# A change to a kernel

A Trainium2 kernel in raw Bass. Each change is traced through the code before it is run; then its result is given, and at the end why.

## The inputs

From the reference program:

~~~python
D_MODEL = 1024
BATCH = 1
SEQ = 128
DEPTH = 1
DEC_BATCH = 1
DEC_SEQ = 1024
PAST_LEN = 128
GRID_W = 64
HEAD_DIM = 64
ATTN_WIDTH = D_MODEL // 2
N_HEADS = ATTN_WIDTH // HEAD_DIM
N_KV_HEADS = max(N_HEADS // 4, 1)
Q_PER_KV = N_HEADS // N_KV_HEADS
KV_WIDTH = N_KV_HEADS * HEAD_DIM
CONV_WIDTH = D_MODEL - ATTN_WIDTH
CONV_K = 3
WINDOW = 128
BLOCK = 128
ROPE_BASE = 10000.0
AXIS_DIM = HEAD_DIM // 2
N_FREQ = AXIS_DIM // 2
N_GROUPS = 4
EXPERTS_PER_GROUP = 8
N_EXPERTS = N_GROUPS * EXPERTS_PER_GROUP
TOP_K = 2
D_EXPERT = D_MODEL // 4
IN_WIDTH = ATTN_WIDTH + 2 * KV_WIDTH + 3 * CONV_WIDTH
EPS = 1e-6
NEG = -1e30
SCALE = HEAD_DIM ** -0.5
kernel_name = "hybrid_swa_shortconv_hmoe_diffusion_step"
_drawn_inputs = setup_inputs
def setup_inputs(seed: int = 0) -> dict:
    key = jax.random.key(seed)
    ks = jax.random.split(key, 32)
    f32 = jnp.float32
    def nrm(k, shape, scale):
        return jax.random.normal(k, shape, f32) * scale
    L, D = DEPTH, D_MODEL
    return {
        "x_prompt": nrm(ks[0], (BATCH, SEQ, D), 1.0),
        "x_sample": nrm(ks[1], (DEC_BATCH, DEC_SEQ, D), 1.0),
        "cache_k": nrm(ks[2], (DEC_BATCH, DEPTH, PAST_LEN, N_KV_HEADS, HEAD_DIM), 1.0),
        "cache_v": nrm(ks[3], (DEC_BATCH, DEPTH, PAST_LEN, N_KV_HEADS, HEAD_DIM), 1.0),
        "c": nrm(ks[4], (DEC_BATCH, D), 1.0),
        "c_ctx": nrm(ks[5], (D,), 1.0),
        "w_mod": nrm(ks[6], (L, D, 6 * D), 0.5 * D ** -0.5),
        "b_mod": nrm(ks[7], (L, 6 * D), 0.02),
        "norm1_g": 1.0 + nrm(ks[8], (L, D), 0.02),
        "w_in": nrm(ks[9], (L, D, IN_WIDTH), D ** -0.5),
        "conv_w": nrm(ks[10], (L, CONV_K, CONV_WIDTH), CONV_K ** -0.5),
        "conv_b": nrm(ks[11], (L, CONV_WIDTH), 0.02),
        "sink": nrm(ks[12], (L, N_HEADS), 0.5),
        "attn_out_g": 1.0 + nrm(ks[13], (L, ATTN_WIDTH), 0.02),
        "conv_out_g": 1.0 + nrm(ks[14], (L, CONV_WIDTH), 0.02),
        "w_o": nrm(ks[15], (L, ATTN_WIDTH + CONV_WIDTH, D), (ATTN_WIDTH + CONV_WIDTH) ** -0.5),
        "norm2_g": 1.0 + nrm(ks[16], (L, D), 0.02),
        "w_coarse": nrm(ks[17], (L, D, N_GROUPS), D ** -0.5),
        "b_coarse": nrm(ks[18], (L, N_GROUPS), 0.01),
        "w_fine": nrm(ks[19], (L, D, N_EXPERTS), D ** -0.5),
        "b_fine": nrm(ks[20], (L, N_EXPERTS), 0.01),
        "w_gate": nrm(ks[21], (L, N_EXPERTS, D, D_EXPERT), D ** -0.5),
        "w_up": nrm(ks[22], (L, N_EXPERTS, D, D_EXPERT), D ** -0.5),
        "w_down": nrm(ks[23], (L, N_EXPERTS, D_EXPERT, D), D_EXPERT ** -0.5),
        "final_g": 1.0 + nrm(ks[24], (D,), 0.02),
    }
def setup_inputs(seed=0):
    import zlib
    import numpy as np
    out = dict(_drawn_inputs(seed))
    spreads = {}
    factors = {'norm1_g': 3.063,
     'conv_b': 8.0,
     'sink': 64.0,
     'attn_out_g': 8.0,
     'conv_out_g': 5.815,
     'norm2_g': 3.738,
     'b_coarse': 6.193,
     'b_fine': 8.0,
     'final_g': 8.106,
     'cache_k': 8.0,
     'cache_v': 8.0}
    for name, (base, spread) in spreads.items():
        noise = np.random.default_rng([zlib.crc32(name.encode()), seed]).standard_normal(out[name].shape)
        drawn = base * np.exp(spread * noise) if base else spread * noise
        out[name] = __import__('jax').numpy.asarray(drawn.astype(out[name].dtype))
    for name, factor in factors.items():
        out[name] = (out[name] * factor).astype(out[name].dtype)
    return out
~~~

## The kernel

This version passes the check below. Parts that the changes do not touch are left out, as marked.

~~~python
import concourse.bass as bass
from concourse import mybir
from contextlib import ExitStack
import numpy as np
P = 128
D = 1024
KD = D // P
N_LAT, N_CTX = 1024, 128
T = N_LAT + N_CTX
NT = T // P
NB = N_LAT // P
HD = 64
KV = 2
QG = 4
H = KV * QG
# ... lines 16 to 21 left out
IN_CHUNKS = 3 * CG + QG + 2
# ... lines 23 to 30 left out
def build(nc, a):
# ... lines 32 to 61 left out
    with root:
# ... lines 63 to 69 left out
        before = sb("before", [P, P])
# ... lines 71 to 92 left out
        with ExitStack() as same:
# ... lines 94 to 99 left out
            pT1 = sb3("pT1", [P, 4, KV, QG, P])
            wo_raw = [sb3(f"wo_raw{i}", [P, D]) for i in range(2)]
            pT = [sb3("pT0", [P, 4, KV, QG, P]), pT1]
            sb3("wo_g_room", [P, D])
            sb3("inv_row_room", [P, QG * P])
# ... lines 105 to 195 left out
        qT = cat[:, 0:QG, :]
        with ExitStack() as st:
# ... lines 198 to 253 left out
            NBLK = NT
            NSTEP = NBLK * QG
            def key_blocks(b):
                return [b] if b == NB else [t for t in range(b - 1, b + 2) if 0 <= t < NB]
            def chunks_of(b):
                return 1 if b == NB else 1 + len(key_blocks(b))
            def mask_of(b):
                first = 0 if 0 < b < NB else 4 * P
                return band[:, first:first + chunks_of(b) * P]
# ... lines 263 to 334 left out
            def att_gpsimd(pool):
# ... lines 336 to 381 left out
                def normalise(m, v):
                    b, slot, q = m // QG, 2 * (m % QG) + v, 2 * m + v
                    wide = chunks_of(b) * P
# ... lines 385 to 388 left out
                for s in range(NSTEP):
                    normalise(s, 0)
                    normalise(s, 1)
                    if s < QG * KD:
                        if s % QG == 1:
                            gain_rows(s // QG)
                        if s % QG >= 2:
                            low_rows(s // QG, s % QG - 2)
            def att_scalar(act):
# ... lines 398 to 509 left out
                def weigh(m, v):
                    b, slot, q = m // QG, 2 * (m % QG) + v, 2 * m + v
                    wide = chunks_of(b) * P
# ... lines 513 to 518 left out
                def take(m):
                    b, j, n = m // QG, m % QG, chunks_of(m // QG)
                    act.wait_ge(s_pT, 2 * m + 1)
                    if m == QG:
                        act.wait_ge(s_rope, 6)
                        act.wait_ge(s_kvout, 32)
                    if b >= 2:
                        act.wait_ge(s_pv, b - 1)
                    act.activation(pT[b % 2][:, 0:n, 0, j, :], PS[:, 4, 0:n * P].rearrange(
                        "p (c q) -> p c q", q=P), ACT.Copy).then_inc(s_pTs[0], 1)
# ... lines 529 to 532 left out
                for s in range(NSTEP + 2):
                    if s >= 2:
                        take(s - 2)
                    if s < NSTEP:
                        weigh(s, 0)
                        weigh(s, 1)
                    if s % QG == (1 if s < QG else 0) and s // QG < KD:
                        wo_high(s // QG)
                    if s == NSTEP - QG:
                        act.wait_ge(s_o, 1)
                        act.activation(cat_hi[0][:], tile(cat, 0), ACT.Copy).then_inc(s_chi, 1)
                    if s == NSTEP - 2:
                        act.wait_ge(s_wolo, 2 * KD)
                        act.activation(csq[:], tile(cat, 0), ACT.Square).then_inc(s_csq, 1)
                    if s == NSTEP - 1:
                        act.activation(unread[:], eps_col[:], ACT.Sqrt)
            def att_vector(dve):
# ... lines 550 to 681 left out
                for n in range(2, NCONV):
# ... lines 683 to 691 left out
                    if n % 3 == 2:
# ... lines 693 to 708 left out
                        gated(n % 2, cat[:, QG + g, :], y_sb[:])
                turn = chain
                chain.eng = dve
                def rope(i, c, dst):
                    dve.wait_ge(s_raw, c + 1)
                    turn.link(dve.tensor_tensor(work[1][:, 0:N_LAT], work[0][:, 0:N_LAT],
                                                cosT, ALU.mult))
                    dve.wait_ge(s_rot, i + 1)
                    turn.link(dve.tensor_tensor(
                        work[2][:, 0:N_LAT].rearrange("p (a n) -> p a n", a=2),
                        PS[:, 6:8, :], sinT.rearrange("p (a n) -> p a n", a=2), ALU.mult))
                    turn.link(dve.tensor_copy(dst[:, N_LAT:T], work[0][:, N_LAT:T]))
                    dve.tensor_tensor(dst[:, 0:N_LAT], work[1][:, 0:N_LAT],
                                      work[2][:, 0:N_LAT], ALU.add).then_inc(s_rope, 1)
                def rope_half(h):
                    cols = slice(h * 512, h * 512 + 512)
                    dst = qT[:, 3, :]
                    dve.wait_ge(s_raw, 6)
                    turn.link(dve.tensor_tensor(work[1][:, cols], work[0][:, cols], cosT[:, cols],
                                                ALU.mult))
                    dve.wait_ge(s_rot, 5)
                    turn.link(dve.tensor_tensor(work[2][:, cols], PS[:, 6 + h, :], sinT[:, cols],
                                                ALU.mult))
                    if h:
                        turn.link(dve.tensor_copy(dst[:, N_LAT:T], work[0][:, N_LAT:T]))
                    dve.tensor_tensor(dst[:, cols], work[1][:, cols], work[2][:, cols], ALU.add
                                      ).then_inc(s_rope, 1)
                def turned_values(part):
                    dve.wait_ge(s_turned, part + 2)
                    first, nb = 4 * part, V_PARTS[part]
                    src = PS[:, 7 - part % 2, 0:nb * P].rearrange("p (b n) -> p b n", n=P)
                    dve.tensor_copy(v_nat[:, first:first + nb, :], src).then_inc(s_nat, 1)
                low(13)
                keep_pair(2)
                add_rows(6, 0)
                add_rows(6, 1)
                low(14)
                add_rows(7, 0)
                dve.wait_ge(s_table, 48)
                rope(0, 0, kT)
                dve.wait_ge(s_turned, 1)
                dve.tensor_copy(nat[:, 0:P], PS[:, 6, 0:P]).then_inc(s_nat, 1)
                dve.tensor_copy(ckT[:], PS[:, 6, P:2 * P]).then_inc(s_nat, 1)
                low(15)
                add_rows(7, 1)
                turned_values(0)
                turned_values(1)
                low(16)
                turned_values(2)
                rope(1, 2, qT[:, 0, :])
                low(17)
                keep_pair(3)
                rope(2, 3, qT[:, 1, :])
                dve.wait_ge(s_modrows, 64)
                dve.wait_ge(s_sink, 32)
                dve.tensor_scalar(neg_sink[:], neg_sink[:], -1.0, None, ALU.mult
                                  ).then_inc(s_sinkcol, 1)
                dve.wait_ge(s_sinkcol, 1)
                dve.tensor_copy(scores[:, :, 0:1], neg_sink[:].unsqueeze(2)
                                ).then_inc(s_sinkcol, 1)
                dve.wait_ge(s_sinkcol, 2)
                rope(3, 4, qT[:, 2, :])
                def negate(m, v):
                    b, slot, q = m // QG, 2 * (m % QG) + v, 2 * m + v
                    wide = chunks_of(b) * P
                    dve.wait_ge(s_score, 2 * m + 2)
                    if b:
                        dve.wait_ge(s_exp, q - H + 1)
                    dve.tensor_tensor_reduce(
                        out=scores[:, slot, 1:wide + 1], in0=PS[:, 2 * (m % 2) + v, 0:wide],
                        in1=mask_of(b), scale=-SCALE, scalar=neg_sink[:, slot:slot + 1],
                        op0=ALU.add, op1=ALU.min,
                        accum_out=neg_max[:, slot:slot + 1]).then_inc(s_masked, 1)
                def take(m):
                    b, j, n = m // QG, m % QG, chunks_of(m // QG)
                    dve.wait_ge(s_pT, 2 * m + 2)
                    if m == QG:
                        dve.wait_ge(s_kvout, 32)
                    if b >= 2:
                        dve.wait_ge(s_pv, b - 1)
                    dve.tensor_copy(pT[b % 2][:, 0:n, 1, j, :], PS[:, 5, 0:n * P].rearrange(
                        "p (c q) -> p c q", q=P)).then_inc(s_pTs[1], 1)
                def invert(m):
                    b, first = m // QG, 2 * (m % QG)
                    dve.wait_ge(s_exp, 2 * m + 2)
                    dve.reciprocal(inv[:, b % 2, first:first + 2],
                                   total[:, b % 2, first:first + 2]).then_inc(s_inv, 1)
                def out(b):
                    dve.wait_ge(s_pv, b + 1)
# ... lines 798 to 818 stand in the diff
                    pe.wait_ge(s_xn, t + 1)
                    if EARLY > t >= 2:
                        pe.wait_ge(s_keptd if t % 2 else s_kept, t // 2)
                    if t > EARLY:
                        pe.wait_ge(s_kept if t % 2 else s_keptd, (t + 1) // 2)
                    cols = xn[t % 2][:].rearrange("p (q k) -> p k q", k=KD)
                    for k in range(KD):
                        last = pe.transpose(
                            PS[:, turn_banks(t)[k // 4], (k % 4) * P:(k % 4 + 1) * P],
                            cols[:, k, :], ident[:])
                    last.then_inc(s_xT, 1)
                def mod_sum(s, bank):
                    pe.wait_ge(s_wm[s % 2], 16 * (s // 2 + 1))
                    for k in range(KD):
                        j = k % 4
                        last = pe.matmul(PS[32 * j:32 * j + 32, bank, :], c_pad[:, k, :],
                                         wms[s % 2][:, k, :], start=k < 4, stop=k >= 4)
                    last.then_inc(s_gemv, 1)
                def mod_cols(s, bank):
                    pe.wait_ge(s_modp, s + 1)
                    for k in range(4):
                        last = pe.matmul(PS[:, bank, 2 * k:2 * k + 2],
                                         modA[:, s * 512 + k * P:s * 512 + (k + 1) * P],
                                         selcol[:], start=True, stop=True)
                    last.then_inc(s_mcol, 1)
                def products(n, k, gs):
                    b = n % 2
                    for g in gs:
                        tok = slice(g * TGN, (g + 1) * TGN + (2 if g == TG - 1 else 0))
                        o = PS[:, 3 * b + g, 0:tok.stop - tok.start]
                        pe.matmul(o, w_hi[b][:, k, :], h_hi[:, k, tok],
                                  start=k == 0, stop=False)
                        pe.matmul(o, w_hi[b][:, k, :], h_lo[:, k, tok],
                                  start=False, stop=False)
                        last = pe.matmul(o, w_lo[b][:, k, :], h_hi[:, k, tok],
                                         start=False, stop=k == KD - 1)
                    if k == KD - 1 and g == TG - 1:
                        last.then_inc(s_proj, 1)
                def project(n):
                    pe.wait_ge(s_wlo, n + 1)
                    for k in range(KD):
                        products(n, k, range(TG))
                def pair_sum(p):
                    pe.wait_ge(s_acc, 32 * (p + 1))
                    if p:
                        pe.wait_ge(s_modp2, p)
                    for j in range(4):
                        last = pe.matmul(PS[32 * j:32 * j + 32, 6, :], ones[:, 0:32],
                                         sums_of[p % 2][:, j, :], start=True, stop=True)
                    last.then_inc(s_gemv2, 1)
                pe.wait_ge(s_ident, 16)
                for t in range(EARLY):
                    turn(t)
                pe.wait_ge(s_cpad, 1)
                mod_sum(0, 4)
                pe.wait_ge(s_const, 32)
                mod_cols(0, 6)
                for _ in range(2):
                    pe.matmul(PS[:, 5, 0:P], ident[:], ident[:], start=True, stop=True)
                    pe.matmul(PS[:, 5, 0:P], ident[:], ident[:], start=True, stop=True)
                pe.wait_ge(s_wlo, 1)
                for k in range(KD):
                    pe.wait_ge(s_hlo, k + 1)
                    products(0, k, range(2))
                    if k == 0:
                        pe.wait_ge(s_wlo, 2)
                    products(1, k, range(2))
                    if k == 0:
                        mod_sum(1, 7)
                    if k == 1:
                        mod_cols(1, 7)
                    if k == 3:
                        turn(6)
                    if k == 4:
                        turn(7)
                    if k == 6:
                        turn(8)
                        pe.wait_ge(s_s1, 4)
                        mod_sum(2, 6)
                mod_sum(3, 7)
# ... lines 899 to 920 left out
                def rotate(i, c):
                    pe.wait_ge(s_raw, c + 1)
                    pe.wait_ge(s_rope, i)
                    if i == 1:
                        pe.wait_ge(s_nat, 5)
                    for half in range(2):
                        last = pe.matmul(PS[:, 6 + half, :], rope_rot[:],
                                         work[0][:, half * 512:half * 512 + 512],
                                         start=True, stop=True)
                    last.then_inc(s_rot, 1)
# ... lines 931 to 934 left out
                def turn_values(part):
                    if part == 0:
                        pe.wait_ge(s_raw, 2)
                    else:
                        pe.wait_ge(s_nat, part + 1)
                    for m in range(V_PARTS[part]):
                        t = 4 * part + m
                        last = pe.transpose(PS[:, 7 - part % 2, m * P:(m + 1) * P],
                                            work[0][:, t * P:(t + 1) * P], ident[:])
                    last.then_inc(s_turned, 1)
                pe.wait_ge(s_ctx, 32)
                for n in range(NCONV, IN_CHUNKS):
                    if n < 14:
                        pe.wait_ge(s_taken, n - 5)
                    else:
                        pe.wait_ge(s_raw, n - 13)
                    pe.wait_ge(s_wlo, n + 1)
                    for k in range(KD):
                        products(n, k, range(TG))
                        if n == 13 and k == 4:
                            pe.wait_ge(s_table, 48)
                            pe.wait_ge(s_modp2, 3)
                            rotate(0, 0)
                        if n == 14 and k == 1:
                            turn_keys()
                        if n == 14 and k == 5:
                            turn_values(0)
                            turn_values(1)
                        if n == 15 and k == 1:
                            turn_values(2)
                        if n == 16 and k == 1:
                            pe.wait_ge(s_rope, 2)
                            pair_sum(3)
                        if n == 16 and k == 5:
                            pe.wait_ge(s_modp2, 4)
                        if n >= 15 and k == 5:
                            rotate(n - 14, n - 13)
                def score(m):
                    b, g = m // QG, m % QG
                    if m >= 2:
                        pe.wait_ge(s_masked, 2 * m - 2)
                    if m == 1:
                        pe.wait_ge(s_raw, 6)
                    if m in (3, QG + 3):
                        pe.wait_ge(s_rope, 5 + m // QG)
                    kb = key_blocks(b)
                    own = kb[0] * P, (kb[-1] + 1) * P
                    parts = [(0, kT, own)] if b == NB else [(0, ckT, (0, P)), (P, kT, own)]
                    for o, keys, (lo, hi) in parts:
                        for v in range(KV):
                            r = slice(HD * v, HD * v + HD)
                            last = pe.matmul(PS[:, 2 * (m % 2) + v, o:o + hi - lo],
                                             cat[r, g, b * P:(b + 1) * P], keys[r, lo:hi],
                                             start=True, stop=True)
                            if o == parts[-1][0]:
                                last.then_inc(s_score, 1)
                def turn(m, v):
                    q = 2 * m + v
                    pe.wait_ge(s_norm, q + 1)
                    if m:
                        pe.wait_ge(s_pTs[v], m)
                    for c in range(chunks_of(m // QG)):
                        last = pe.transpose(PS[:, 4 + v, c * P:(c + 1) * P],
                                            probs[q % 4][:, 1 + c * P:1 + (c + 1) * P],
                                            ident[:])
                    last.then_inc(s_pT, 1)
                def values(b, c):
                    n = chunks_of(b)
                    if c == 0:
                        for v in range(KV):
                            pe.wait_ge(s_pTs[v], QG * (b + 1))
                        if b >= 2:
                            pe.wait_ge(s_o, b - 1)
                    for v in range(KV):
                        r = slice(HD * v, HD * v + HD)
                        if b < NB and c == 0:
                            w = cv[:, r]
                        else:
                            w = v_nat[:, key_blocks(b)[c - 1 if b < NB else 0], r]
                        last = pe.matmul(PS[r, 6 + b % 2, :], w, pT[b % 2][:, c, v, :, :],
# ... lines 1015 to 1036 stand in the diff
        sb34("wo_hi_held", [P, KD, D], F32R)
        sb34("wo_lo_held", [P, KD, D], F32R)
        stack23.close()
        s_p4 = sem("s_p4")
        s_p5 = sem("s_p5")
        s_clear4 = sem("s_clear4")
        s_rows = [sem(f"s_rows{c}") for c in range(2)]
        s_xt = [sem(f"s_xt{i}") for i in range(2)]
        s_csq = sem("s_csq")
        s_folded = sem("s_folded")
        s_chi = sem("s_chi")
        s_clo = sem("s_clo")
        s_sums = sem("s_sums")
        s_gstd = sem("s_gstd")
        s_grs = sem("s_grs")
        s_main = sem("s_main")
        s_att = sem("s_att")
        s_comb = sem("s_comb")
        s_gm = sem("s_gm")
        s_x2 = sem("s_x2")
        s_xsq = sem("s_xsq")
        s_xstd = sem("s_xstd")
        s_xr = sem("s_xr")
        s_h2a = sem("s_h2a")
        s_h2 = sem("s_h2")
        s_h2out = [sem(f"s_h2out{i}") for i in range(2)]
        s_h2T = sem("s_h2T")
        s_h2Tc = sem("s_h2Tc")
        s_route = sem("s_route")
        s_logit = sem("s_logit")
        s_rexp = sem("s_rexp")
        s_rdve = sem("s_rdve")
        s_both = sem("s_both")
        s_prefix = sem("s_prefix")
        s_within = sem("s_within")
        s_match = sem("s_match")
        s_tabps = sem("s_tabps")
        s_tabread = sem("s_tabread")
        s_count = sem("s_count")
        s_empty = sem("s_empty")
        s_tab = sem("s_tab")
        s_xclear = sem("s_xclear")
        s_bias = sem("s_bias")
        s_gate = sem("s_gate")
        s_gatesum = sem("s_gatesum")
        s_gx = [sem(f"s_gx{i}") for i in range(3)]
        s_zero = sem("s_zero")
        s_hi = sem("s_hi")
        s_lo = sem("s_lo")
        s_wgu = [[sem(f"s_wgu{i}_{h}") for h in range(2)] for i in range(3)]
        s_wd = [sem(f"s_wd{i}") for i in range(3)]
        stack45 = ExitStack()
        sb45 = allocator(stack45, "right")
        slotf = sb45("slotf", [P, TOPK, NT])
        entry = sb45("entry", [P, TOPK, NT, 2, NE])
        tab = sb45("tab", [P, NE], I32)
        tabg = sb45("tabg", [P, NE], I32)
        gtab = sb45("gtab", [P, NE])
        of_ctx = sb45("of_ctx", [P, NE])
        tabacc = sb45("tabacc", [P, 2 * NE])
        count = sb45("count", [P, 1], I32)
        with ExitStack() as st:
            sb4 = allocator(st, "right")
            with ExitStack() as same:
                allocator(same, "right")("below_xrows", [P, 3 * D])
                xrows = allocator(same, "right")("xrows", [P, 3, D])
            with ExitStack() as same:
                allocator(same, "right")("below_gu_hi", [P, 6 * D])
                gu_hi0 = allocator(same, "right")("gu_hi0", [P, 2, HALF], F32R)
            rows = sb4("rows", [P, 2, 3, D])
            halved = [[sb4(f"cat_{part}{i}", [P, KD, P], F32R) for part in ("hi", "lo")]
                      for i in range(2)]
            cat_hi, cat_lo = zip(*halved)
            xt = [sb4(f"xt{i}", [P, D]) for i in range(2)]
            h2_0 = sb4("h2_0", [P, D])
            csq = sb4("csq", [P, KD, P])
            h2 = [h2_0, sb4("h2_1", [P, D])]
            h2T = sb4("h2T", [P, KD, P])
            w_rt = sb4("w_rt", [P, KD, P // 2])
            b_rt = sb4("b_rt", [P, NROUTE])
# ... lines 1117 to 1314 left out
            def mix_vector(dve):
# ... lines 1316 to 1374 left out
                def lowest(out, values, best, numbers, t0, n, scratch):
                    if n == 1:
                        link(dve.scalar_tensor_tensor(scratch, values, best[:, t0:t0 + 1],
                                                      rep(numbers, 1), ALU.is_equal, ALU.mult))
                    else:
                        link(dve.tensor_tensor(scratch, values, spread(best[:, t0:t0 + n],
# ... lines 1381 to 1525 left out
            def main_group(pe, t, n, g):
# ... lines 1527 to 1533 left out
                if t == 0:
                    pe.wait_ge(s_masked, 2 * NT * QG - 2 + 2 * g)
# ... lines 1536 to 1554 left out
            def mix_tensor(pe):
                def main(t):
                    for n in range(2):
                        for g in range(2):
                            if n == 1 and g == 1:
                                turn(t - 1)
# ... lines 1561 to 1568 left out
                def turn(t):
                    pe.wait_ge(s_h2, t + 1)
                    if t:
                        pe.wait_ge(s_h2Tc, t)
                    turn_chunks(t, range(KD))
# ... lines 1574 to 2247 left out
def kernel(**inputs):
# ... lines 2249 to 2253 left out
    pair = np.concatenate([np.r_[g * HD:(g + 1) * HD, (QG + g) * HD:(QG + g + 1) * HD]
                           for g in range(QG)])
# ... lines 2256 to 2285 left out
    free, before, after = np.zeros((P, P)), np.where(m >= q, 0, NEG), np.where(m <= q, 0, NEG)
# ... lines 2287 to 2298 left out
    arrays = {
# ... lines 2300 to 2305 left out
        "sink": x["sink"].reshape(KV, QG).T.reshape(1, H), "norm2_g": x["norm2_g"], "final_g": x["final_g"][None],
# ... lines 2307 to 2327 left out
~~~

## The check

Each version is built for the chip and then run in the instruction-level simulator with its race detector on. The run must end, and the outputs must be finite and agree with the reference within bounds. A version can fail by a data race, a semaphore race, a deadlock, NaN or inf, wrong values, a read of memory that it has not written, or a refusal by the build. The simulator fills memory that was never written with NaN and refuses most reads of bytes that still belong to an earlier tile. The race detector takes semaphore waits and drains, with what follows from them, as order. Queue order serves between TensorE's matmuls and transposes, except in the row-tile case below; on another engine it does not order a compute instruction's write after an earlier compute instruction's read, whatever the distance. It also counts as data races, when nothing orders them, two engines on one PSUM bank and 32-partition quadrant, reads included; two matmuls from different row tiles of one tiling mode into one bank and quadrant; and two Pool instructions in which different Q7 cores both read or both write the same 16 partitions, the cores being counted from each operand's start partition. A wait on an engine's compute instruction covers its earlier compute instructions. Most reads of SBUF or PSUM bytes last written under another tensor's name are refused, padding included.

## Change 1, to the kernel above

~~~diff
--- before.py
+++ after.py
@@ -798,21 +798,30 @@
                     dve.tensor_copy(cat[:, 0:QG, b * P:(b + 1) * P],
                                     PS[:, 6 + b % 2, :].rearrange("p (g q) -> p g q", q=P)
                                     ).then_inc(s_o, 1)
-                for s in range(NSTEP + 6):
+                for s in range(0, NSTEP + 6, 2):
                     if s < NSTEP:
                         negate(s, 0)
                         negate(s, 1)
-                    if s in (1, 3):
-                        rope_half(s // 2)
-                    if 2 <= s < NSTEP + 2:
+                    if s == 2:
+                        rope_half(1)
+                    if 0 < s <= NSTEP:
+                        invert(s - 1)
+                    if s < NSTEP:
+                        negate(s + 1, 0)
+                        negate(s + 1, 1)
+                    if s == 0:
+                        rope_half(0)
+                    if 0 < s <= NSTEP:
                         take(s - 2)
                     if s < NSTEP:
                         invert(s)
-                    if s == NSTEP - 3:
+                    if 0 < s <= NSTEP:
+                        take(s - 1)
+                    if s == NSTEP - 4:
                         dve.wait_ge(s_chi, 1)
                         dve.tensor_tensor(cat_lo[0][:], tile(cat, 0), raw(cat_hi[0][:]),
                                           ALU.subtract).then_inc(s_clo, 1)
-                    if s % QG == 1 and s > 2 * QG:
+                    if s % QG == 0 and s > 2 * QG:
                         out(s // QG - 2)
             def att_tensor(pe):
                 def turn(t):
@@ -1015,22 +1024,31 @@
                                          start=c == 0, stop=c == n - 1)
                     if c == n - 1:
                         last.then_inc(s_pv, 1)
-                for s in range(NSTEP + 6):
-                    if s < NSTEP:
-                        score(s)
-                    if s == 1:
-                        rotate(4, 5)
-                    if 2 <= s < NSTEP + 2:
-                        turn(s - 2, 0)
-                        turn(s - 2, 1)
-                    if s >= 6:
-                        b, c = (s - 6) // QG, (s - 6) % QG
-                        if c < chunks_of(b):
-                            values(b, c)
+                def turn_both(m):
+                    if 0 <= m < NSTEP:
+                        turn(m, 0)
+                        turn(m, 1)
+                def values_at(s):
+                    b, c = (s - 6) // QG, (s - 6) % QG
+                    if s >= 6 and c < chunks_of(b):
+                        values(b, c)
+                def first_main(s):
                     if s == NSTEP + 2:
                         square_sums(pe, 0)
                     if NSTEP - 1 <= s < NSTEP + 3:
                         main_group(pe, 0, (s + 1 - NSTEP) // 2, (s + 1 - NSTEP) % 2)
+                for s in range(0, NSTEP + 6, 2):
+                    if s < NSTEP:
+                        score(s)
+                        score(s + 1)
+                    if s == 0:
+                        rotate(4, 5)
+                    turn_both(s - 2)
+                    values_at(s)
+                    values_at(s + 1)
+                    turn_both(s - 1)
+                    first_main(s)
+                    first_main(s + 1)
         stack12.close()
         stack34 = ExitStack()
         sb34 = allocator(stack34)
~~~

### Trace

1. The diff, in order.
 - DVE loop: `range(NSTEP + 6)` becomes `range(0, NSTEP + 6, 2)`. `negate`, `invert` and `take` are paired (s_masked, s_inv, s_pTs[1]; banks 0-3 and 5).
 - `rope_half(0)` and `rope_half(1)` sit at s 0 and 2 (s_rope, banks 6 and 7, qT).
 - The `cat_lo[0]` subtraction moves from `s == NSTEP - 3` to `NSTEP - 4` (s_chi, s_clo).
 - The `out` test becomes `s % QG == 0 and s > 2 * QG` (s_o, s_pv, banks 6/7, cat).
 - PE loop: step 2, two `score` calls, `rotate(4, 5)` at 0, `turn_both(s - 2)`, two `values_at`, `turn_both(s - 1)`, two `first_main`.

2. Constants: NT = 9, QG = 4, so NSTEP = 36, and s runs 0, 2, ..., 40. Negate covers s and s+1 for s = 0..34, so m = 0..35 in order. Invert(s-1) runs for s = 2..36 and invert(s) for s = 0..34, giving the order 0, 1, 2, ..., 35. Takes run s-2, s-1 for s = 2..36, again 0..35. These counts lose nothing.

3. PE counts: scores 0..35. turn_both is guarded by `0 <= m < NSTEP`; s = 0 gives m = -2 and -1, both skipped, and s = 36 gives 34 and 35. values_at(6) and (7) give b = 0, c = 0 and 1; the last trip gives values_at(40) and (41), c = 2 and 3 of b = 8, where `chunks_of(8)` = 1, so both are skipped. The only chunk of b = 8 runs at s = 38. All products remain.

4. Can the first trips lock? PE trip 0 runs score(0), then score(1) (s_raw 6), then rotate(4,5) with s_rope 4 from rope(0..3). DVE trip 0 runs negate(0), negate(1), rope_half(0) (s_rot 5), invert(0). PE trip 2: score(2) needs s_masked 2, and score(3) needs s_masked 4 and s_rope 5. All of these are produced by DVE trip 0. score(7) needs s_rope 6, from rope_half(1) in DVE trip 2. The opening is free of a cycle.

5. A middle trip, s = 12. score(12) and (13) need s_masked 22 and 24, which are negate(10) and negate(11) of DVE trip 10. turn(10) needs s_pTs 10, that is take(9), at the end of DVE trip 10, and norm(10), which rests on invert(10) in that trip. DVE invert(11) needs weigh(11), which follows ACT take(9). invert(12) needs weigh(12), after ACT take(10), after turn(10) in PE trip 12. turn(11) then needs takes of 10 on both engines, and DVE take(10) stands before invert(12). No circular wait shows in the printed lines.

6. Do the WAR waits on the score banks survive? score(m) still waits s_masked 2m-2, which covers negate(m-2), the last reader of banks 2*(m%2)+v. The slot waits in negate (`q - H + 1`) are unchanged. Closed by those lines.

7. Is every `out(b)` still called? The original test was `s % QG == 1 and s > 2 * QG`: s = 9 gives 9 // 4 - 2 = 0, s = 13 gives 1, and s = 41 gives 8. That is out(0)..out(8), nine increments of s_o. The new test is `s % QG == 0 and s > 2 * QG`. At s = 8, 8 > 8 is false, so no call. At s = 12, 12 // 4 - 2 = 1, so out(1). At s = 40, out(8). The calls are out(1)..out(8): out(0) is never issued, and s_o ends at 8 instead of 9.

8. What follows for data? out(0) is the only printed copy from bank 6 into `cat[:, 0:QG, 0:P]` for block 0. Without it those columns keep the rotated queries, since `qT = cat[:, 0:QG, :]`. ACT at s = 32 waits `s_o` 1, now met by out(1), and copies tile(cat, 0) into cat_hi[0]. Token tile 0 would enter the output projection with q in place of attention. The values are finite and wrong.

9. What follows for the waits on s_o inside attention? values(b,0) with b >= 2 waits s_o b-1, which now means out(b-1) in place of out(b-2). values(2,0) at PE trip 14 needs one increment: out(1) at DVE s = 12, which needs s_pv 2. values(1,3) is at s = 13, in PE trip 12, so this passes. values(8,0) at trip 38 needs 7: out(7) at DVE s = 36, which needs s_pv 8. values(7) has 3 chunks, s = 34..36, and its last one is in PE trip 36, ahead of 38. The attention loops still end. Bank 6 is rewritten by values(2) with block 0 never read out, and no reader is left to race.

10. And beyond attention? Tile 8 of cat is written by out(8), now the eighth increment. A reader of tile t in the mix phase needs an order after out(t); the printed ACT line for tile 0 waits s_o 1, a t+1 form. In that form tile 8 would need 9, and s_o stops at 8. The Trainium skill's page on debugging hangs names an unsatisfiable semaphore wait as a usual cause of a hang. The mix lines that wait on s_o are left out, so the total of 9 being demanded is an inference: any consumer that must follow the final out would naturally wait for NT increments.

11. The rest: the s_chi wait at DVE s = 32 comes after take(31), and ACT raises s_chi in its own step 32 after weigh(32), whose negate(32) is already done. main_group at s = 35 wants s_masked 70, and at s = 36 wants 72; negate(35) supplies the 72nd in DVE trip 34. Neither adds a fault.

12. Weighing: the lost out(0) is certain on every schedule. Its first visible effect depends on whether something waits for the ninth s_o. If a tile 8 reader, or a reuse of banks 6/7, waits for 9, the run stops before any output is compared. If all later waits ask for at most 8, tile 0 is wrong instead. The forecast is a hang, with wrong values as the alternative.

Verdict before the run: it deadlocks (chance of passing: 2 in 100).

### Result

The version deadlocked.

~~~text
DeadlockException: Deadlock detected!
simulate(): machine quiescent with 17 timeline(s) still parked — deadlock:
  core 0 I-1686: parked on SemWait { wait: SyncWait { sync_type: semaphore, id: 188, ant_name: Some("s_sums"), wait_mode: sem_ge_imm, wait_value: Some(2), wait_reg: None }, receive_overhead_ns: 4 }
  core 0 I-185: parked on SemWait { wait: SyncWait { sync_type: semaphore, id: 195, ant_name: Some("s_x2"), wait_mode: sem_ge_imm, wait_value: Some(2), wait_reg: None }, receive_overhead_ns: 0 }
  core 0 I-3450: parked on SemWait { wait: SyncWait { sync_type: semaphore, id: 189, ant_name: Some("s_gstd"), wait_mode: sem_ge_imm, wait_value: Some(2), wait_reg: None }, receive_overhead_ns: 11 }
  core 0 I-6875: parked on SemWait { wait: SyncWait { sync_type: semaphore, id: 170, ant_name: Some("s_o"), wait_mode: sem_ge_imm, wait_value: Some(9), wait_reg: None }, receive_overhead_ns: 12 }
  core 0 I-738: parked on SemWait { wait: SyncWait { sync_type: semaphore, id: 184, ant_name: Some("s_csq"), wait_mode: sem_ge_imm, wait_value: Some(3), wait_reg: None }, receive_overhead_ns: 35 }
[cut]
~~~

## Trying a fix

Step 7 found it: `s > 2 * QG` rejects s = 8, so out(0) is never issued and `s_o` ends at 8. The message's I-6875, parked on `s_o` for 9, confirms step 10. The bound must admit 8; the even loop stays.

~~~diff
--- before.py
+++ after.py
@@ -822,5 +822,5 @@
                         dve.tensor_tensor(cat_lo[0][:], tile(cat, 0), raw(cat_hi[0][:]),
                                           ALU.subtract).then_inc(s_clo, 1)
-                    if s % QG == 0 and s > 2 * QG:
+                    if s % QG == 0 and s >= 2 * QG:
                         out(s // QG - 2)
             def att_tensor(pe):
~~~

Calls at s = 8, 12, ..., 40 now give out(0) to out(8), so `s_o` reaches 9. PE trip 4b + 8 ends block b's products before the second turns that DVE takes ahead of out(b); values(b + 2, 0) comes later, at 4b + 14. No cycle appears. The remaining risk is a race in left-out ACT, Pool or mix lines that the deadlock hid, so a pass is likely. Chance of passing: 88 in 100.

The patched version passed the check.

The run confirms that the repaired bound passes with its one changed line tested alone, though the patched version was not run on a chip. It cures the fault and gives up nothing of the pairing. The forecast's "PE trip 4b + 8 ends block b's products" fails for b = 8: that block's one product is in trip 38, and trip 40 has no turns or takes. The feared race did not appear.

## Why change 1 failed

The deciding rule comes from the code and the message: a semaphore wait above the total of its increments never ends. Before the change the odd residue protected these lines: the first candidate above `2 * QG` was 9, so the strict bound lost nothing. A chip would hang too, since the Trainium skill's page on debugging hangs names unsatisfiable semaphore waits as a cause; not run there.

The trace in hindsight. Step 7 decided it, and the recount agrees.

Step 10 rested on left-out lines in supposing that a later reader asks for nine `s_o` increments; the message settles that. Step 12 left open whether a hang or wrong values would come first, and the result settles this as the hang.

The second effect in step 8, queries left in the columns of block 0, was not reached by a completed run. It comes from the same missing call, and the patched version does not have it. The attention-loop waits in steps 4, 5 and 9 recount correctly.

To carry over. When a loop's stride or a guard inside it changes, list the first and last calls under the old and new guards, since a strict bound such as `s > 2 * QG` can drop the first one. Then compare the semaphore's total increments with its largest wait.
